# A change to a kernel

A Trainium2 kernel in Tile. Each change is traced through the code before it is run; then its result is given, and at the end why.

## The inputs

From the reference program:

~~~python
D_MODEL = 1024
BATCH = 1
SEQ = 2048
DEPTH = 2
GRID_W = 64
CTX_LEN = 256
D_MIX = 1024
FOUR_GROUPS = 4
FOUR_DIM = 64
D_FOUR = FOUR_GROUPS * FOUR_DIM
NA_HEADS = 6
NA_HEAD_DIM = 64
D_NA = NA_HEADS * NA_HEAD_DIM
NA_KH = 8
NA_KW = 16
GLA_HEADS = 4
GLA_DK = 48
GLA_DV = 96
D_GLA_K = GLA_HEADS * GLA_DK
D_GLA_V = GLA_HEADS * GLA_DV
GLA_RANK = 16
GLA_TAU = 16.0
GLA_CHUNK = 64
ROPE_BASE = 10000.0
EPS = 1e-6
IN_SIZES = (D_FOUR, D_FOUR, D_NA, D_NA, D_NA, D_NA, D_GLA_K, D_GLA_K, D_GLA_V, D_GLA_V, GLA_RANK, GLA_RANK)
D_IN = sum(IN_SIZES)
IN_SPLITS = tuple(int(s) for s in np.cumsum(IN_SIZES)[:-1])
kernel_name = "hybrid_fourier_natten_gla_dit"
_first_inputs = setup_inputs
_narrow_inputs = setup_inputs
~~~

The reference program's inputs, by name, type and shape:

~~~text
x: float32 [1, 2048, 1024]
c: float32 [1, 1024]
ctx: float32 [1, 256, 1024]
c_ctx: float32 [1024]
w_ada: float32 [2, 1024, 3072]
b_ada: float32 [2, 3072]
norm_w: float32 [2, 1024]
w_in: float32 [2, 1024, 3232]
w_four: float32 [2, 256, 256]
rpb: float32 [2, 6, 15, 31]
w_alpha_fwd: float32 [2, 16, 192]
b_alpha_fwd: float32 [2, 192]
w_alpha_bwd: float32 [2, 16, 192]
b_alpha_bwd: float32 [2, 192]
gla_norm_w: float32 [2, 96]
w_out: float32 [2, 1024, 1024]
norm_f: float32 [1024]
~~~

## The kernel

This version passes the check below. Parts that the changes do not touch are left out, as marked.

~~~python
from contextlib import ExitStack
import numpy as np
import concourse.bass as bass
import concourse.tile as tile
from concourse import mybir
from concourse._compat import with_exitstack
F32 = mybir.dt.float32
F32R = mybir.dt.float32r
F16 = mybir.dt.float16
BF16 = mybir.dt.bfloat16
I32 = mybir.dt.int32
AF = mybir.ActivationFunctionType
# ... lines 13 to 18 left out
KB = 8
# ... lines 20 to 62 left out
def body(ctx: ExitStack, tc: tile.TileContext, a, out, dbg=None):
    nc = tc.nc
    V, S, G, TE = nc.vector, nc.scalar, nc.gpsimd, nc.tensor
    def sb(name, bufs=1, side="left"):
# ... lines 67 to 69 left out
    wp = ctx.enter_context(sb("wp", 3))
    ps = ctx.enter_context(tc.tile_pool(name="ps", bufs=2, space=PSUM))
    dr = ctx.enter_context(tc.tile_pool(name="dr", bufs=1, space=DRAM))
    def bank(tag):
        return ps.tile([P, 512], F32, tag=tag, name="b_" + tag)
# ... lines 75 to 94 left out
    def top_a(src, S=S):
        dg = wp.tile([P, P], F32, tag="dg", name="dg", bufs=2)
        S.activation(out=dg, in_=ident, func=AF.Copy, scale=src)
        return dg
    def top_b(dg, te=TE, tag="b"):
        pt = bank(tag)
        te.matmul(out=pt[:, 0:P], lhsT=ones, rhs=dg, start=True, stop=True)
        return pt
    def top_c(dst, pt, V=V):
        V.tensor_reduce(out=dst, in_=pt[:, 0:P], op=ALU.max, axis=AX.X)
    def ada(l, pool):
# ... lines 106 to 108 left out
        def chunk(c, pool=pool):
            v, te = Pin(tc, V), Pin(tc, TE)
# ... lines 111 to 152 left out
        def mod(V=V, S=S, G=G, te=TE, tag="b"):
# ... lines 154 to 161 left out
            mx = pool.tile([P, 4], F32, tag="ada_mx", name="ada_mx", bufs=1)
            V.tensor_reduce(out=mx[:, 0:1], in_=ab, op=ALU.max, axis=AX.XY)
            top_c(mx[:, 1:2], top_b(top_a(mx[:, 0:1], S), te, tag), V)
            V.tensor_scalar(out=xinv[l], in0=mx[:, 1:2], scalar1=1e-30, scalar2=1.0 / BIG, op0=ALU.max, op1=ALU.mult)
            V.reciprocal(out=mx[:, 2:3], in_=xinv[l])
            V.tensor_scalar_mul(modA[l], ra, mx[:, 2:3])
            V.tensor_scalar_mul(modS[l], sc[:, :, 0:8], mx[:, 2:3])
        return chunk, mod, (load_r, mm_r, fin_r)
    def rms(pool, xt, junk, S=S, G=G):
        st = pool.tile([P, 4], F32, tag="rst", name="rst")
        S.activation(out=junk, in_=xt, func=AF.Square, accum_out=st[:, 0:1])
        G.tensor_scalar(out=st[:, 1:2], in0=st[:, 0:1], scalar1=1.0 / DM, scalar2=EPS, op0=ALU.mult, op1=ALU.add)
        G.tensor_tensor(out=st[:, 2:3], in0=st[:, 1:2], in1=neghalf[:, 0:1], op=ALU.pow)
        return st[:, 2:3]
    def put_t(tiles, xh, te=TE):
        t0 = min(tiles) * P
        pts = []
        for g in range(4):
            pt = bank("bc"[g % 2])
            pts.append(pt)
            for q in range(2):
                kb = 2 * g + q
                for t, z in zip(tiles, xh):
                    c0 = q * 256 + t * P - t0
                    te.transpose(out=pt[:, c0:c0 + P], in_=z[:, kb * P:(kb + 1) * P], identity=ident)
        return pts
    def put_e(pool, l, tiles, pts, V=V, S=S, G=G, hook=None):
        w2 = 0 if tiles[0] < NL else 1
        t0 = min(tiles) * P
        for g, pt in enumerate(pts):
            u = pool.tile([P, 2, 256], F32, tag="hu", name="hu", bufs=3)
            for q in range(2):
                kb = 2 * g + q
                src = pt[:, q * 256:(q + 1) * 256]
                if q == 0 or g in PE_A:
                    S.activation(out=u[:, q, :], in_=src, func=AF.Identity, scale=modA[l][:, w2, kb:kb + 1], bias=modS[l][:, w2, kb:kb + 1])
                else:
                    V.tensor_scalar(out=u[:, q, :], in0=src, scalar1=modA[l][:, w2, kb:kb + 1], scalar2=modS[l][:, w2, kb:kb + 1], op0=ALU.mult, op1=ALU.add)
            ks = slice(2 * g, 2 * g + 2)
            V.tensor_copy(hx[:, 0, ks, t0:t0 + 256], u)
            (G if g < 3 else V).tensor_tensor(out=hx[:, 1, ks, t0:t0 + 256], in0=u, in1=hx[:, 0, ks, t0:t0 + 256], op=ALU.subtract)
            if hook:
                hook(g)
    def load_a(l, name, fin=True, pin=False, stage=None):
        off, n = GOFF[name]
        st = stage(KB * n) if stage else wp.tile([P, KB * 256], F32, tag="ws", name="ws", bufs=1)[:, 0:KB * n]
# ... lines 208 to 212 left out
    def sum_a(w, V=V, S=S):
        _, _, st, sm = w
        V.tensor_reduce(out=sm[:, 0:1], in_=st, op=ALU.max, axis=AX.X, apply_absolute_value=True)
        return w, top_a(sm[:, 0:1], S)
    def sum_b(w, dg, te=TE, tag="b"):
        return w, top_b(dg, te, tag)
    def sum_c(w, pt, V=V):
        _, _, st, sm = w
        top_c(sm[:, 1:2], pt, V)
        V.tensor_scalar(out=sm[:, 2:3], in0=sm[:, 1:2], scalar1=1e-30, scalar2=1.0 / BIG, op0=ALU.max, op1=ALU.mult)
        V.reciprocal(out=sm[:, 3:4], in_=sm[:, 2:3])
        return w
    def load_b(l, n, st, sm, pool=None, fin=True, V=V, S=S, go=True):
        w2 = (pool() if pool else wp).tile([P, 2, KB * 256], F16, tag="w2", name="w2", bufs=None if pool is None else 2)
        hi, lo = w2[:, 0, 0:KB * n], w2[:, 1, 0:KB * n]
        def hi_p(i, m):
            z = slice(i * KB * n // m, (i + 1) * KB * n // m)
            S.activation(out=hi[:, z], in_=st[:, z], func=AF.Copy, scale=sm[:, 3:4])
        def lo_p(i, m):
            z = slice(i * KB * n // m, (i + 1) * KB * n // m)
            V.scalar_tensor_tensor(out=lo[:, z], in0=st[:, z], scalar=sm[:, 3:4], in1=hi[:, z], op0=ALU.mult, op1=ALU.subtract)
# ... lines 234 to 241 left out
        w = dict(hi=hi.rearrange("p (k n) -> p k n", n=n), lo=lo.rearrange("p (k n) -> p k n", n=n), inv=sm[:, 4:5], half=sm[:, 5:6], eighth=sm[:, 6:7], qs=sm[:, 7:8], scales=scales, hi_p=hi_p, lo_p=lo_p)
# ... lines 243 to 247 left out
    def proj_tok(po, w, c0, n, t, te=TE, part=(0, 1)):
        i = part[0] * 3 * KB // part[1]
        for k in range(part[0] * KB // part[1], (part[0] + 1) * KB // part[1]):
            for xi, wi in ((0, "hi"), (0, "lo"), (1, "hi")):
                te.matmul(out=po, lhsT=hx[:, xi, k, t * P:(t + 1) * P], rhs=w[wi][:, k, c0:c0 + n], start=(i == 0), stop=(i == 3 * KB - 1))
                i += 1
    def proj_ch(pt, w, c0, t0, n, perm=False, te=TE, part=(0, 1)):
        for k in range(part[0] * KB // part[1], (part[0] + 1) * KB // part[1]):
            for z, (xi, wi) in enumerate(((0, "hi"), (1, "hi"), (0, "lo"))):
# ... lines 257 to 259 left out
                te.matmul(out=pt[:, 0:n], lhsT=w[wi][:, k, c0:c0 + P], rhs=r, start=(k == 0 and z == 0), stop=(k == KB - 1 and z == 2))
# ... lines 261 to 264 left out
    def four_x(ug, b, W, te=TE, s=S):
# ... lines 266 to 270 left out
    def four_g(ug, b, W, te=TE, s=S, v=V, js=(0, 1)):
# ... lines 272 to 280 left out
    def four(l, last, ug, gates, hooks):
        u = ug["u"]
        def hook(n=1):
            for _ in range(n):
                if hooks:
                    hooks.pop(0)()
        with ExitStack() as st:
# ... lines 288 to 299 left out
            for cs in range(2):
                for rt in range(2):
                    pt = bank("a")
                    TE.matmul(out=pt[:, 0:256], lhsT=bd[:, cs, :], rhs=wf[:, rt, :], start=True, stop=True)
# ... lines 304 to 307 left out
            def pq_of(src_c, src_s, ntl, sc):
                for lt in range(ntl):
                    for cs, src in ((0, src_c), (1, src_s)):
                        pt = bank("a")
                        for rt in range(2):
                            TE.matmul(out=pt[:, 0:256], lhsT=src(rt, lt), rhs=Mx[:, cs, rt, :], start=(rt == 0), stop=(rt == 1))
# ... lines 314 to 320 left out
            for nm in ("f1", "f2", "f3"):
# ... lines 322 to 341 left out
                for j in range(2):
                    pa, pb = bank("b"), bank("c")
                    bs = wk.tile([P, 512], F32, tag="bs", name="bs", bufs=1)
                    if ntl == 1:
                        for cs, pt in ((0, pa), (1, pb)):
                            TE.matmul(out=pt[:, 0:q], lhsT=PQ[:, 0, cs, j * P:(j + 1) * P], rhs=tt[:, cs, 0, :], start=True, stop=True)
# ... lines 348 to 352 left out
                    for cs, pt in ((0, pa), (1, pb)):
                        for par in range(2):
                            for i in range(nb):
                                TE.matmul(out=pt[:, par * q2:(par + 1) * q2], lhsT=PQ[:, par * nb + i, cs, j * P:(j + 1) * P], rhs=tt[:, cs, par * nb + i, :], start=(i == 0), stop=(i == nb - 1))
# ... lines 357 to 362 left out
                    G.tensor_tensor(out=u[:, j, h + q:h + q + q2], in0=dm[:, lo2], in1=dm[:, hi2], op=ALU.subtract)
                    V.tensor_tensor(out=u[:, j, Lv - 1:Lv - 1 - q2:-1], in0=bs[:, lo2], in1=bs[:, hi2], op=ALU.add)
                    G.tensor_tensor(out=u[:, j, h + q - 1:h + q2 - 1:-1], in0=bs[:, lo2], in1=bs[:, hi2], op=ALU.subtract)
                Lv = h
            for base, sc in ((0, scl),) + (() if last else ((L, scc),)):
                src = lambda rt, lt: u[:, rt, base + lt * P:base + (lt + 1) * P]
                pq_of(src, src, 2, sc)
                for j in range(2):
                    pa = bank("b")
                    for cs in range(2):
                        for lt in range(2):
                            TE.matmul(out=pa[:, cs * 256:cs * 256 + 129], lhsT=PQ[:, lt, cs, j * P:(j + 1) * P], rhs=tabs["f4"][:, cs, lt, :], start=(lt == 0), stop=(lt == 1))
# ... lines 375 to 380 left out
            for b in ([] if last else [4]) + [0, 1, 2, 3]:
                t0, n = BLOCKS[b]
                for j in range(2):
                    gt = ug["g"][:, j, t0:t0 + n]
                    if b == 4:
                        G.tensor_tensor(out=gt, in0=u[:, j, L:T], in1=gt, op=ALU.mult)
                    else:
                        for step, base, cnt in ((2, 1024 + 256 * b, 256), (4, 512 + 128 * b, 128), (8, 256 + 64 * b, 64), (0, 64 * b, 64)):
# ... lines 389 to 392 left out
                            G.tensor_tensor(out=gt[:, sl], in0=u[:, j, base:base + cnt], in1=gt[:, sl], op=ALU.mult)
                    nc.sync.dma_start(out=mixd[l][b][:, j, :], in_=gt)
    def spread(a_, b_):
        out_ = []
        j = 0
        for i, z in enumerate(a_, 1):
            out_.append(z)
            while j < i * len(b_) // len(a_):
                out_.append(b_[j])
                j += 1
        return out_ + b_[j:]
    def w_steps(l, name, put=None, pool=None, part=None, d=None, pin=False, sc=True, tag="b", lag=1, stage=None):
        d = {} if d is None else d
        v, s, te = Pin(tc, V), Pin(tc, S), Pin(tc, TE)
# ... lines 407 to 425 left out
        def hi(i):
# ... lines 427 to 429 left out
        def lo(i):
            d["o"]["lo_p"](i, 4)
            if i == 3:
                if sc:
                    d["o"]["scales"]()
                put(d["o"])
        def end():
            lo(3)
        end.must = True
        his, los = ([lambda f=f, i=i: f(i) for i in range(4)] for f in (hi, lo))
# ... lines 440 to 444 left out
    def na(l, last, W, side, st):
        with ExitStack() as bst:
# ... lines 447 to 451 left out
            v, s, g, te = (Pin(tc, e) for e in (V, S, G, TE))
# ... lines 453 to 514 left out
            def kv_v(p, b):
# ... lines 516 to 525 left out
                def tr():
# ... lines 527 to 530 left out
                    hi = d["vt"][0].rearrange("p m (a v) -> p m a v", v=64)[:, :, 0:3:2, :]
                    s.copy(out=hi, in_=pv)
                    d["pv"], d["hi"] = pv, hi
                def lo():
                    v.tensor_tensor(out=d["vt"][1].rearrange("p m (a v) -> p m a v", v=64)[:, :, 0:3:2, :], in0=d["pv"], in1=d["hi"], op=ALU.subtract)
                    VT[p, b] = d["vt"]
                return proj("kv", p, 1, b, b < 4, fin), [tr, lo]
# ... lines 538 to 540 left out
            def load_tm(p, b):
                for h in range(2):
                    if b == 0:
                        TMi[p, h] = t = ek.tile([P, TMW], BF16, tag=f"TMi{h}", name="tmi")
                        G.dma_start(out=t, in_=a["tm"][l, 2 * p + h, :, 0:TMW])
                    TMe[p, b, h] = t = ek.tile([P, 1024], BF16, tag=f"TMe{h}", name="tme")
                    z = TMW + (1024 if b == 3 else 0)
                    G.dma_start(out=t, in_=a["tm"][l, 2 * p + h, :, z:z + 1024])
# ... lines 549 to 564 left out
            def st_m(p, b):
# ... lines 566 to 577 left out
                def rowmax(h, tt):
# ... lines 579 to 604 left out
                    else:
# ... lines 606 to 616 left out
                        else:
                            m2 = 64 * n2 + 256
                            te.matmul(out=pm[:, 0:n1 * 64], lhsT=lq, rhs=kr(kb, ro, n1), start=True, stop=True)
                            te.matmul(out=pm2[:, 64 * n2:m2], lhsT=lq, rhs=kc, start=True, stop=True)
                            te.matmul(out=pm2[:, 0:64 * n2], lhsT=lq, rhs=kr(kb + 1, 0, n2), start=True, stop=True)
                            top(0, pm, n1 * 64, tab[:, 256:c1])
                            top(1, pm2, m2, tab[:, c1:TMW])
# ... lines 624 to 666 left out
            def packs(p, b, d):
                t0, nq = BLOCKS[b]
                res = []
                for h in range(2):
                    lst = [("c", cc) for cc in range(2)]
                    if b < 4:
                        pk_ = [[]]
                        tot = 0
                        for i in range(8):
# ... lines 676 to 679 left out
                            if tot + len(rows) * 40 > 512:
                                pk_.append([])
                                tot = 0
                            pk_[-1].append((i, rows[0], len(rows)))
                            tot += len(rows) * 40
                        lst += [(hf, z) for hf in range(2) for z in pk_]
                    res += [dict(p=p, b=b, h=h, t0=t0, nq=nq, kind=k, arg=z, first=j == 0, last=j == len(lst) - 1, d=d) for j, (k, z) in enumerate(lst)]
                return res
            def score(c):
# ... lines 689 to 708 left out
                hf = c["kind"]
# ... lines 710 to 712 left out
                for (i, q0, nr) in c["arg"]:
                    R = 4 * i
                    kblk, ro = divmod(R, 8)
                    s_mm(pst[:, pos:pos + nr * 40], kblk, hf * 256 + ro * 32, q0 - 8 * b, nr, 24 * hf)
                    lay.append((i, q0, nr, pos))
                    pos += nr * 40
                for (i, q0, nr, p0) in lay:
                    R = 4 * i
                    q = q0
                    while q < q0 + nr:
# ... lines 723 to 732 left out
                        v.scalar_tensor_tensor(out=pt[:, c0:c0 + m * 40], in0=pst[:, c0:c0 + m * 40], scalar=sc[p][:, 0:1], in1=TS[:, hf, s0 * 40:(s0 + m) * 40], op0=ALU.mult, op1=ALU.add)
                        q += m
                return lambda: exp(pt, pos)
            def value(c):
# ... lines 737 to 749 left out
                else:
                    hf = c["kind"]
                    for li, (i, q0, nr, p0) in enumerate(c["lay"]):
                        ov = lambda r: po[r, (q0 - 8 * b) * 64:(q0 - 8 * b + nr) * 64].rearrange("p (r c) -> p r c", c=64)[:, :, 24 * hf:24 * hf + 40]
                        mm(i // 2, 2 * hf + i % 2, p0, nr * 40, ov, False, c["last"] and li == len(c["lay"]) - 1)
# ... lines 755 to 763 left out
            def fill(i):
# ... lines 765 to 767 left out
                seq, late = [], []
                mark = {}
                def push(x, cost=1.3):
                    nonlocal late
                    for z in x:
                        seq.append((cost, z))
                        if late:
                            seq.append((0.0, late[0]))
                            late = late[1:]
                vs, trs = [], []
                ms, fs = [], []
                pre_, scl = [], []
                if i + 1 < len(units):
                    np_, nb_ = units[i + 1]
                    if nb_ == 0:
                        pre_.append(lambda: load_tm(np_, 0))
                        pre_.append(lambda: set_sc(np_))
                        scl = scale_tm(np_, 0)
                    if b == 1:
                        pre_.append(lambda: load_tm(p, 3))
# ... lines 788 to 790 left out
                    late = y
                    mark["q"] = len(seq) + 2
                    ms, fs = st_m(np_, nb_)
                if b == 0:
                    pre_.append(lambda: set_gsc(p))
# ... lines 796 to 800 left out
                for z in kvs:
                    x, y = kv_k(*z)
                    push(x)
                    late = y
                for z in kvs:
# ... lines 806 to 808 left out
                    late = y
# ... lines 810 to 821 left out
                for q, (w_, z) in enumerate(seq):
                    f = fe * at / we if q < ne else fe + (1 - fe) * (at - we) / (tot - we)
                    pos.append(f)
                    ev.append((f, z))
# ... lines 826 to 832 left out
                if ms:
                    m = len(ms) // 2
# ... lines 835 to 841 left out
                    ev += zip(ts, ms)
# ... lines 843 to 849 left out
                for z, gp in zip(sd, gaps):
                    ev.append((at, z))
# ... lines 852 to 872 left out
            ms, fs = st_m(*units[0])
            w_ = v1[:1] + t0_ + v1[1:] + t1_
            run(scale_tm(0, 0))
            run((spread(ms, w_) if len(ms) >= len(w_) else spread(w_, ms)) + fs)
# ... lines 877 to 882 left out
            def flush():
                if pend:
                    pend.pop()()
            for i, (p, b) in enumerate(units):
# ... lines 887 to 890 left out
                for z in fill(i):
# ... lines 892 to 897 left out
                    if j + D < len(flat):
                        pend.append(score(flat[j + D]))
# ... lines 900 to 916 left out
    def gla_pre(l, st, wk, c, nxt):
        v, s, g, te = (Pin(tc, e) for e in (V, S, G, TE))
# ... lines 919 to 953 left out
        va = w_steps(l, "gva", c["W"].append, pool=lambda: c["kp"])
        vb = w_steps(l, "gvb", c["W"].append, pool=lambda: c["kp"], stage=lambda n: c["st"].tile([P, n], F32, name="ws2"))
# ... lines 956 to 980 left out
    def gla(l, last, W1, W2, pre, p2done, na_tail, nst):
        order2 = list(range((NL if last else NT) - 1, -1, -1))
        pre["tmp"].close()
        with ExitStack() as st:
            with ExitStack() as st1_:
# ... lines 986 to 994 left out
                for i in range(2):
                    G.memset(lgP[i], 0.0)
                    G.memset(QK[i], 0.0)
# ... lines 998 to 1082 left out
                def qkT(it):
# ... lines 1084 to 1087 left out
                    for i in range(2):
# ... lines 1089 to 1093 left out
                        s_["T"].append(qt)
# ... lines 1095 to 1131 left out
                def oin(it):
                    s_ = st_.pop(it)
# ... lines 1134 to 1141 left out
                v, s, g, te = (Pin(tc, e) for e in (V, S, G, TE))
# ... lines 1143 to 1160 left out
                for i in range(2):
                    ATm.append(kpb.tile([P, 2, 512], F32, name=f"ATm{i}"))
# ... lines 1163 to 1165 left out
                for it in range(NT):
# ... lines 1167 to 1198 left out
                    if it == 3:
                        W5.append(load_b(*wst, V=v, S=s))
            with ExitStack() as st2_:
                (wo, wo_fetch, wo_hi, wo_lo), (fetch, prep, prepb, prep2, prep3) = p2done()
# ... lines 1203 to 1262 left out
                for i, t in enumerate(order2 + [None]):
# ... lines 1264 to 1274 left out
                    if i in (9, 13):
                        pp[-1] = prep3(*pp[-1], V=v)
                    if i in (7, 11):
                        pp.append(prep(*pf.pop(0), V=v, S=s))
# ... lines 1279 to 1282 left out
                        nb_ += 1
                    cur = None
                    if t is not None:
                        cur = dict(t=t, gt=wk.tile([P, 384], F32, tag="gt", name="gt", bufs=3), qt=nxt[0], ot=nxt[1])
                        gate(cur, 0)
                        if i + 1 < n2:
                            nxt = load2(order2[i + 1])
                    if i in (5, 6, 14):
                        pf.append(fetch(order2[min(i - 5, 2)]))
                    if cur:
                        gate2(cur, 0)
                        gate(cur, 1)
                        inter(cur)
                    if pend2:
                        store(pend2)
                    if i % 4 in (1, 2) and i < 16:
                        wo_hi(i // 4, i % 4 - 1, s)
                    if i in (8, 12):
                        pp[-1] = prep2(*prepb(*pp[-1], te=te), V=v, S=s)
                    pend2, pend = pend, cur
                norm2(pend2)
                done = out_mm(wo, *pp.pop(0), te=te)
                store(pend2)
        return dict(w=wo, fetch=fetch, prep=prep, prepb=prepb, prep2=prep2, prep3=prep3, ready=pp[0], mx=pf[0], done=done)
    def wo_scale(l, c):
        sm = wosc[l]
        v, s, te = Pin(tc, V), Pin(tc, S), Pin(tc, TE)
        d = {}
        @dma_step
        def s0():
            d["w"] = st = wp.tile([P, KB * 256], F32, tag="ws", name="ws", bufs=1)
            nc.sync.dma_start(out=st.rearrange("p (a n) -> p a n", a=2), in_=a["w_out"][l, 2 * c * P:(2 * c + 2) * P, :].rearrange("(a p) n -> p a n", p=P))
        def s1():
            z = 1 if c else 0
            v.tensor_reduce(out=sm[:, z:z + 1], in_=d["w"], op=ALU.max, axis=AX.X, apply_absolute_value=True)
            if c:
                v.tensor_tensor(out=sm[:, 0:1], in0=sm[:, 0:1], in1=sm[:, 1:2], op=ALU.max)
            if c == 3:
                d["dg"] = top_a(sm[:, 0:1], s)
        def s1b():
            d["pt"] = top_b(d["dg"], te)
        def s2():
            top_c(sm[:, 1:2], d["pt"], v)
            v.tensor_scalar(out=sm[:, 2:3], in0=sm[:, 1:2], scalar1=1e-30, scalar2=1.0 / BIG, op0=ALU.max, op1=ALU.mult)
            v.reciprocal(out=sm[:, 3:4], in_=sm[:, 2:3])
        return [s0, s1] + ([lambda: None, lambda: None, s1b, s2] if c == 3 else [])
    def load_wo(l, pool):
        sm = wosc[l]
        w = pool.tile([P, 2, KB, DM], F16, name="wo")
        st = {}
        def fetch(c):
            st[c] = wp.tile([P, KB * 256], F32, tag="ws", name="ws", bufs=1)
            nc.sync.dma_start(out=st[c].rearrange("p (a n) -> p a n", a=2), in_=a["w_out"][l, 2 * c * P:(2 * c + 2) * P, :].rearrange("(a p) n -> p a n", p=P))
        def hi(c, q, s):
            s.activation(out=w[:, 0, 2 * c + q, :], in_=st[c][:, q * 1024:(q + 1) * 1024], func=AF.Copy, scale=sm[:, 3:4])
        def lo(c, q, v):
            v.scalar_tensor_tensor(out=w[:, 1, 2 * c + q, :], in0=st[c][:, q * 1024:(q + 1) * 1024], scalar=sm[:, 3:4], in1=w[:, 0, 2 * c + q, :], op0=ALU.mult, op1=ALU.subtract)
        return w, fetch, hi, lo
    def out_prep(l, pool):
        sm = wosc[l]
        def fetch(t):
            mx = pool.tile([P, KB, P], F32, tag="mx", name="mx", bufs=2)
            nc.sync.dma_start(out=mx, in_=mix_tile(l, t))
            return t, mx
        def prep(t, mx, V=V, S=S):
            ms = wp.tile([P, 8], F32, tag="ms", name="ms", bufs=4)
            V.tensor_reduce(out=ms[:, 0:1], in_=mx, op=ALU.max, axis=AX.XY, apply_absolute_value=True)
            return t, mx, ms, top_a(ms[:, 0:1], S)
        def prepb(t, mx, ms, dg, te=TE):
            return t, mx, ms, top_b(dg, te)
        def prep2(t, mx, ms, pt, V=V, S=S):
            top_c(ms[:, 1:2], pt, V)
            V.tensor_scalar(out=ms[:, 2:3], in0=ms[:, 1:2], scalar1=1e-30, scalar2=1.0 / BIG, op0=ALU.max, op1=ALU.mult)
            V.reciprocal(out=ms[:, 3:4], in_=ms[:, 2:3])
            V.tensor_tensor(out=ms[:, 4:5], in0=ms[:, 2:3], in1=sm[:, 2:3], op=ALU.mult)
            m2 = pool.tile([P, 2, KB, P], F16, tag="m2", name="m2", bufs=2)
            mxf = mx.rearrange("p k t -> p (k t)")
            S.activation(out=m2[:, 0].rearrange("p k t -> p (k t)"), in_=mxf, func=AF.Copy, scale=ms[:, 3:4])
            return t, mxf, ms, m2
        def prep3(t, mxf, ms, m2, V=V):
# ... lines 1363 to 1376 stand in the diff
            kp = st.enter_context(sb("ok", 1, "right"))
            wk = st.enter_context(sb("owk", 2, "right"))
            gts = kp.tile([P, 2, DM], F32, name="gts")
            nc.sync.dma_start(out=gts.rearrange("p a n -> p (a n)"), in_=gated[l].rearrange("a b -> (a b)").unsqueeze(0).to_broadcast([P, 2 * DM]))
            if last:
                nf = kp.tile([P, DM], F32, name="nf")
                nc.sync.dma_start(out=nf, in_=a["norm_f"][0:1, :].to_broadcast([P, DM]))
            held = []
            v, s, g, te = (Pin(tc, e) for e in (V, S, G, TE))
            def fetch_x(t):
                xt = wk.tile([P, DM], F32, tag="xt", name="xt", bufs=4 if last else 3)
                nc.sync.dma_start(out=xt, in_=xin(t))
                return xt
            def evac(t, ms, pts, xt):
                gi = 0 if t < NL else 1
                fast = last and t == 0
                xn = wk.tile([P, DM], F32, tag="xn", name="xn", bufs=3)
                sp = wk.tile([P, 4], F32, tag="sp", name="sp")
                for hf in range(2):
                    sl = slice(hf * 512, (hf + 1) * 512)
                    v.scalar_tensor_tensor(out=xn[:, sl], in0=pts[hf], scalar=ms[:, 4:5], in1=gts[:, gi, sl], op0=ALU.mult, op1=ALU.mult)
                    (v if fast else g).tensor_tensor(out=xn[:, sl], in0=xn[:, sl], in1=xt[:, sl], op=ALU.add)
                    if fast:
                        s.activation(out=xt[:, sl], in_=xn[:, sl], func=AF.Square, accum_out=sp[:, hf:hf + 1])
                        v.tensor_tensor(out=xn[:, sl], in0=xn[:, sl], in1=nf[:, sl], op=ALU.mult)
                if not last:
                    nc.sync.dma_start(out=xres[t * P:(t + 1) * P, :], in_=xn)
                return t, xt, xn, sp
            def finish(t, xt, xn, sp):
                if last and t == 0:
                    g.tensor_tensor(out=sp[:, 2:3], in0=sp[:, 0:1], in1=sp[:, 1:2], op=ALU.add)
                    g.tensor_scalar(out=sp[:, 2:3], in0=sp[:, 2:3], scalar1=1.0 / DM, scalar2=EPS, op0=ALU.mult, op1=ALU.add)
                    g.tensor_tensor(out=sp[:, 3:4], in0=sp[:, 2:3], in1=neghalf[:, 0:1], op=ALU.pow)
                    r = sp[:, 3:4]
                else:
                    r = rms(wk, xn, xt, S=s, G=g)
                if not last:
                    xh = wk.tile([P, DM], F32, tag="xh", name="xh")
                    v.tensor_scalar_mul(xh, xn, r)
                    held.append((t, xh))
                elif t == 0:
                    v.tensor_scalar_mul(xt[:, 0:512], xn[:, 0:512], r)
                    s.activation(out=xt[:, 512:DM], in_=xn[:, 512:DM], func=AF.Copy, scale=r)
                    for sl in (slice(0, 512), slice(512, DM)):
                        nc.sync.dma_start(out=out[t * P:(t + 1) * P, sl], in_=xt[:, sl])
# ... lines 1422 to 1456 stand in the diff
        return xres[t * P:(t + 1) * P, :]
    fst = {0: ExitStack()}
    ug = {}
    with sb("s0", 2, "right") as s0:
        ast = ExitStack()
        ah = ast.enter_context(sb("ah", 2))
        ccol = s0.tile([P, KB, 2], F32, name="ccol", bufs=1)
        nc.sync.dma_start(out=ccol, in_=a["cc"])
        th = s0.tile([P, KB, 2], F32, name="th", bufs=1)
        S.activation(out=th, in_=ccol, func=AF.Tanh, scale=0.5)
        V.scalar_tensor_tensor(out=sil, in0=th, scalar=1.0, in1=ccol, op0=ALU.add, op1=ALU.mult)
        V.tensor_scalar_mul(sil, sil, 0.5)
        bc = s0.tile([P, 16], F32, name="bc", bufs=1)
        nc.sync.dma_start(out=bc, in_=a["bcol"])
        v, s, g, te = (Pin(tc, e) for e in (V, S, G, TE))
        W0 = {}
        wx = w_steps(0, "fx", lambda w: W0.__setitem__("x", w), pin=True, sc=False, tag="pj")
        wg = w_steps(0, "fg", lambda w: W0.__setitem__("g", w), pin=True, tag="pj")
        def step(z, n=1):
            for _ in range(n):
                if z:
                    z.pop(0)()
        chunk0, mod, (load_r, mm_r, fin_r) = ada(0, s0)
        pairs = list(range(NT - 2, -1, -2))
        xs, rs, ra = {}, {}, {}
        def fetch(i):
            if i < len(pairs):
                xs[i] = xt = s0.tile([P, 2, DM], F32, tag="xt", name="xt", bufs=3)
                for q in range(2):
                    tc.keep_in_program_order(nc.sync.dma_start(out=xt[:, q, :], in_=xin0(pairs[i] + q)))
        def norm_a(i):
            if i < len(pairs):
                junk = s0.tile([P, DM], BF16, tag="junk", name="junk", bufs=1)
                rs[i] = [rms(s0, xs[i][:, q, :], junk, S=s, G=g) for q in range(2)]
        def norm_b(i):
            if i < len(pairs):
                for q in range(2):
                    v.tensor_scalar_mul(xs[i][:, q, :], xs[i][:, q, :], rs[i][q])
        def put_a(i):
            if i < len(pairs):
                ra[i] = put_t([pairs[i], pairs[i] + 1], [xs[i][:, q, :] for q in range(2)], te=te)
        def put_b(i):
            def hook(k):
                if k == 0:
                    norm_b(i + 1)
                step(wg, 2)
            norm_a(i + 1)
            put_e(s0, 0, [pairs[i], pairs[i] + 1], ra[i], V=v, S=s, G=g, hook=hook)
            fetch(i + 3)
        pts = []
        fetch(0)
        step(wx)
        ws = [load_r(c, ah) for c in range(4)]
        norm_a(0)
        norm_b(0)
        put_a(0)
        for c in range(8):
            if c + 4 < 8:
                ws.append(load_r(c + 4, ah))
            pts.append(mm_r(ws[c], te))
            if c:
                fin_r(c - 1, s0, pts[c - 1], bc, te, v, s)
            step(wx, 2)
        fetch(1)
        step(wg)
        fetch(2)
        step(wx, 99)
        Wx = W0["x"]
        fin_r(7, s0, pts[7], bc, te, v, s)
        ast.close()
        ug[0] = four_pool(fst[0])
        mod(v, s, g, te, "pj")
        Wx["scales"]()
        norm_a(1)
        norm_b(1)
        put_e(s0, 0, [pairs[0], pairs[0] + 1], ra[0], V=v, S=s, G=g, hook=lambda k: step(wg, 2))
        fetch(3)
        for n, (f, b) in enumerate(((0, 4), (1, 4), (0, 3), (1, 3), (0, 2), (1, 2), (0, 1), (1, 1), (0, 0)), 1):
            if n < len(pairs):
                put_a(n)
# ... lines 1537 to 1541 left out
    for l in range(2):
# ... lines 1543 to 1556 left out
        hooks = ([] if last else w_steps(l, "kv0", store(W, ("kv", 0)))) + w_steps(l, "qg0", store(W, ("qg", 0)))
        four(l, last, ug[0], gates, hooks)
# ... lines 1559 to 1561 left out
        if not last:
            chunk, mod, _ = ada(1, wp)
            jobs += [chunk(c) for c in range(8)] + [[lambda: mod(Pin(tc, V), Pin(tc, S), Pin(tc, G), Pin(tc, TE))]]
# ... lines 1565 to 1568 left out
        def side(p, b, wk):
# ... lines 1570 to 1577 left out
            for _ in range(njobs[b]):
                if jobs:
                    res += jobs.pop(0)
# ... lines 1581 to 1591 left out
        def next_w(n, i):
# ... lines 1593 to 1596 left out
            elif i == 2:
                nw[n] = sum_c(*sum_b(*nw[n], te=Pin(tc, TE)), V=v)
            else:
                nw[n] = load_b(*nw[n], V=v, S=s)
        hooks = [] if last else [lambda n=n, i=i: next_w(n, i) for n in ("fx", "fg", "kv0") for i in range(4)]
# ... lines 1602 to 1608 left out
        outproj(l, last, xin1 if l else xin0, hooks=hooks, mid=mid, **op)
# ... lines 1610 to 1670 left out
def _bias_index():
# ... lines 1672 to 1682 left out
    def ts_rows():
        rows = []
        for d in range(11):
            rows.append((16, 16 + d - 3))
        for i in range(2):
            for q in range(4):
                rows.append((4 * i, q))
        for i in (6, 7):
            for q in (29, 30, 31):
                rows.append((4 * i, q))
# ... lines 1693 to 1696 left out
    for hf in range(2):
        qc = (0 if hf == 0 else 24) + np.arange(40)
        for n, (R, qr) in enumerate(ts_rows()):
            ts[:, hf, n, :] = cell(qr, qc[None, :], (R + kr_)[:, None], (hf * 32 + kc_)[:, None], False)
# ... lines 1701 to 1711 left out
def layout(i):
# ... lines 1713 to 1722 left out
    wi = i["w_in"].reshape(2, KB, P, -1)
    o["w_in"] = np.concatenate([wi[:, :, :, idx[n]].transpose(0, 2, 1, 3).reshape(2, P, KB * w) for n, w in GROUPS], axis=2)
# ... lines 1725 to 1750 left out
~~~

## The check

Each version is built for the chip and then run in the instruction-level simulator with its race detector on. The run must end, and the outputs must be finite and agree with the reference within bounds. A version can fail by a data race, a semaphore race, a deadlock, NaN or inf, wrong values, a read of memory that it has not written, or a refusal by the build. The simulator fills memory that was never written with NaN and refuses most reads of bytes that still belong to an earlier tile. Tile gives a tile its slot at its first write; tiles of one tag take their slots in the order in which the code first writes them, while other ready work may be reordered; a deadlock over slots is found when the kernel is built. The race detector takes semaphore waits and drains, with what follows from them, as order. Queue order serves between TensorE's matmuls and transposes, except in the row-tile case below; on another engine it does not order a compute instruction's write after an earlier compute instruction's read, whatever the distance. It also counts as data races, when nothing orders them, two engines on one PSUM bank and 32-partition quadrant, reads included; two matmuls from different row tiles of one tiling mode into one bank and quadrant; and two Pool instructions in which different Q7 cores both read or both write the same 16 partitions, the cores being counted from each operand's start partition. A wait on an engine's compute instruction covers its earlier compute instructions. Most reads of SBUF or PSUM bytes last written under another tensor's name are refused, padding included.

## Change 1, to the kernel above

~~~diff
--- before.py
+++ after.py
@@ -1363,14 +1363,19 @@
             V.scalar_tensor_tensor(out=m2[:, 1].rearrange("p k t -> p (k t)"), in0=mxf, scalar=ms[:, 3:4], in1=m2[:, 0].rearrange("p k t -> p (k t)"), op0=ALU.mult, op1=ALU.subtract)
             return t, ms, m2
         return fetch, prep, prepb, prep2, prep3
-    def out_mm(w, t, ms, m2, te=TE):
+    def out_mm(w, t, ms, m2, te=TE, parts=0):
         pts = [bank("pj"), bank("a")]
         n = 3 * KB
         terms = [(k, mi, wi) for k in range(KB) for mi, wi in ((0, 0), (0, 1), (1, 0))]
         order = [(i, hf) for i in range(n) for hf in range(2)] if t else [(i, hf) for hf in range(2) for i in range(n)]
-        for i, hf in order:
-            k, mi, wi = terms[i]
-            te.matmul(out=pts[hf], lhsT=m2[:, mi, k, :], rhs=w[:, wi, k, hf * 512:(hf + 1) * 512], start=(i == 0), stop=(i == n - 1))
+        def some(lo, hi):
+            for i, hf in order[lo:hi]:
+                k, mi, wi = terms[i]
+                te.matmul(out=pts[hf], lhsT=m2[:, mi, k, :], rhs=w[:, wi, k, hf * 512:(hf + 1) * 512], start=(i == 0), stop=(i == n - 1))
+        if parts:
+            cuts = [2 * n * z // parts for z in range(parts + 1)]
+            return (t, ms, pts), [lambda z=z: some(*cuts[z:z + 2]) for z in range(parts)]
+        some(0, 2 * n)
         return t, ms, pts
     def outproj(l, last, xin, w, hooks, mid, fetch, prep, prepb, prep2, prep3, ready, mx, done):
         with ExitStack() as st:
@@ -1422,35 +1427,51 @@
                 else:
                     v.scalar_tensor_tensor(out=xt, in0=xn, scalar=r, in1=nf, op0=ALU.mult, op1=ALU.mult)
                     nc.sync.dma_start(out=out[t * P:(t + 1) * P, :], in_=xt)
-            def put():
+            def turn():
                 if len(held) == 2:
                     tiles = [z[0] for z in held]
-                    put_e(wk, l + 1, tiles, put_t(tiles, [z[1] for z in held], te=te), V=v, S=s, G=g)
+                    r = tiles, put_t(tiles, [z[1] for z in held], te=te)
                     held.clear()
+                    return r
+            def put(r):
+                if r:
+                    put_e(wk, l + 1, *r, V=v, S=s, G=g)
             ready = [ready]
-            prev = None
+            prev = late = None
             for t in range(done[0], -1, -1):
                 xt = fetch_x(t)
-                cur = out_mm(w, *ready.pop(0), te=te) if prev else done
+                cur, parts = out_mm(w, *ready.pop(0), te=te, parts=3) if prev else (done, [])
+                for f in parts[0:1]:
+                    f()
+                turned = turn()
+                for f in parts[1:2]:
+                    f()
                 if prev:
                     prev = evac(*prev)
+                if late:
+                    ready.append(prep3(*late, V=v))
+                    late = None
                 if t > 1:
                     z = prep(*mx, V=v, S=s)
-                    if t > 2:
-                        mx = fetch(t - 3)
+                if t > 2:
+                    mx = fetch(t - 3)
                 if prev:
                     finish(*prev)
-                if t > 1:
-                    z = prep2(*prepb(*z, te=te), V=v, S=s)
+                put(turned)
                 if hooks and t < done[0] and t % 4:
                     hooks.pop(0)()
-                put()
                 if t > 1:
-                    ready.append(prep3(*z, V=v))
+                    z = prepb(*z, te=te)
+                for f in parts[2:]:
+                    f()
+                if t > 1:
+                    late = prep2(*z, V=v, S=s)
                 prev = *cur, xt
             mid()
+            turned = turn()
             finish(*evac(*prev))
-            put()
+            put(turned)
+            put(turn())
     def xin0(t):
         return a["x"][t * P:(t + 1) * P, :] if t < NL else a["ctx"][(t - NL) * P:(t - NL + 1) * P, :]
     def xin1(t):
~~~

### Trace

1. The diff, hunk by hunk.
- Hunk 1: `out_mm` gains `parts`. It still takes `bank("pj")` and `bank("a")` up front, but returns three closures that write the 48 matmuls later.
- Hunk 2a: `put()` splits into `turn()`, which runs `put_t` (four PSUM tiles, tags b, c, b, c), and `put(r)`, which runs `put_e` (tag `hu`, writes `hx`).
- Hunk 2b: the loop order becomes part 0, `turn`, part 1, `evac`, late `prep3`, `prep`, `fetch` (tag `mx`, bufs 2), `finish` (tag `xh`), `put`, hook, `prepb` (tag b), part 2, `prep2` (tag `m2`, bufs 2).
- Hunk 2c: the tail becomes `mid`, `turn`, `finish(evac)`, `put`, `put(turn())`.

2. Matmul split. n = 24, so `cuts` = [0, 16, 32, 48], and every index of `order` is issued once.
- For t > 0, part 0 holds i = 0..7 for both halves, with `start=(i == 0)`.
- For t = 0, part 0 holds hf 0 with i = 0..15, and hf 1 starts at index 24, in part 1.
- The transposes and the `top_b` matmul between parts write tags b and c. The pj and a tiles are live then, and two live tiles do not share a bank. The Trainium skill, "PSUM — Partial Sum Buffer", states that a first matmul clears written-bits only in its own bank, so both groups keep accumulating.
- `evac` of these tiles runs one trip later, after part 2 has been written.

3. The `ready` queue, with T0 = `done[0]`. On entry `ready` holds tile T0−1 and `mx` holds tile T0−2.
- Trip T0: `cur = done`. `prep` runs on tile T0−2, `fetch(T0−3)` follows, and `late` = prep2 of T0−2.
- Trip T0−1: pops T0−1, then `prep3(late)` appends T0−2.
- Trip T0−2: pops T0−2, which was appended one trip earlier.
- Trip 2: prepares tile 0 and sets `late`. Trip 1 pops tile 1 and appends tile 0. Trip 0 pops tile 0.
- No pop meets an empty list. `t > 2` implies `t > 1`, so the un-nested `fetch` runs on the same trips as before.

4. Tag `m2`, 2 slots. `prep2` at the end of trip t writes m2(t−2) and needs the slot of m2(t). The last readers of m2(t) are part 2 of trip t, written just above it. m2(t−1) holds the other slot until trip t−1. The lo half of m2(t−2) is written by `prep3` in trip t−1 and first read in trip t−2. Both halves precede their readers.

5. Tag `mx`, 2 slots. In trip t, `fetch(t−3)` needs a slot while mx(t−2) is live.
- The previous holder is mx(t−1). Its last reader is the late `prep3`, which stands above `prep` and `fetch` in trip t.
- At trip T0, tile T0−1 was already finished in `gla`.
- That late `prep3` is what frees the slot.
- `ms` (4 slots): ms(t+1) is read by `evac` before `prep` writes ms(t−2). ms(t), ms(t−1) and ms(t−2) are then live, which is 3 of 4.

6. Tags pj and a, 2 slots each. Part 0 of trip t needs the slot of pts(t+2), which `evac` read in trip t+1. pts(t+1) is read later in trip t from the other slot. This matches the earlier slot use.

7. `held` and tag `xh`, 2 slots by `sb("owk", 2, "right")`, for the non-last layer. SEQ 2048 + CTX 256 gives 18 tiles. The first entry of `order2` is NT−1 = 17; the lines that form `pp` are left out.
- Trip 16 finishes tile 17 and trip 15 finishes tile 16.
- Trip 14: `turn` sees 2 entries, transposes them and clears `held`. `finish(15)` then needs an `xh` slot, and the transposes that read both slots were written earlier.
- `turn` always precedes `finish`, so `held` never reaches 3.
- Turns fall on trips 14, 12, …, 0. Trip 0 turns (3, 2) and finishes tile 1.
- Tail: the first `turn()` sees 1 entry and returns None. `finish` adds tile 0, and `put(turn())` handles (1, 0).
- All nine pairs are written, and `w2` from `tiles[0]` is unchanged. On the last layer `held` stays empty.

8. Tags b and c, 2 slots each. Does anything take a b or c slot between `turn` and `put`, when all four slots are held?
- Between them stand part 1 (pj, a), `evac`, `prep3`, `prep`, `fetch` and `finish`. `prep` calls only `top_a`, which writes SBUF tag `dg`.
- `prepb` and the hook (`sum_b`, tag b) both stand after `put(turned)`. Their matmul waits for `put_e` group 0 to release a slot.
- `put_e` depends on ScalarE, VectorE and GpSimd work whose TensorE inputs (the transposes, the previous trip's matmuls) come earlier in program order, so no cycle forms there.

9. The hook next to `prepb`. Order on a hook trip: the hook's `top_b` takes a b slot, and its `top_c` in `sum_c` reads it within the same hook. `prepb` takes the other slot, part 2 follows, and `top_c` in `prep2` reads it. The next `turn` needs two b slots, and both readers were written in an earlier trip. Every b tile is first written in the order of its `bank()` call.

10. Tag `dg`, 2 slots. `prep` writes a `dg`, and its reader `prepb` now stands after the hook.
- The hook steps i = 0, 1 are left out. The printed `sum_a` returns a `dg` that `sum_b` reads at step i = 2, a later hook trip.
- Run: trip A has prep dg P1, hook dg H, and `prepb` reads P1, so 2 are live. Trip B has prep dg P2 in the slot of P1, with H still live. The hook reads H and `prepb` reads P2.
- A skipped hook trip (`t % 4 == 0`) keeps H live one trip longer, while P tiles cycle in the other slot, each read within its trip.
- Tile hands out slots from the free pool, so the peak is 2 of 2.

11. The tail around `mid()`. Its body is left out. The printed loop leaves no b or c tile pending at `mid()`, because `put(turned)` of trip 0 and `turn()` sit on either side of it. Pair (1, 0) of `hx` is written after `mid()` both before and after the change. Pair (3, 2) moves from trip 1 to trip 0 and is still ahead of `mid()`.

12. Engines and space. No operand is new. The transposes write PSUM from TensorE, and `put_e` reads the banks from ScalarE and VectorE under Tile's same-bank serialisation. No pool or tag changes size. The hook now follows `put_e` instead of preceding it. Its printed steps touch weight tiles, not `hx`.

13. Weighing. Values are preserved: the same 48 matmuls per tile and the same nine pairs. The riskiest new access is `prepb`'s `bank("b")` while `turn` holds all four b/c slots. It is closed by `put(turned)` standing above the hook and above `z = prepb(*z, te=te)`. The next risk is the `mx` slot, closed by the late `prep3`, its last reader. `dg` runs at its limit but does not exceed it. The remaining risk is a slot deadlock through the unprinted hook steps. The forecast is a pass.

Verdict before the run: it passes the check (chance of passing: 82 in 100).

### Result

The version passed the check. It also gave the right result on a Trainium2 chip.

## Why change 1 passed

A near version deadlocked:

~~~text
DeadlockException: Deadlock detected!
Tile ws_15535 (needed by I-15536, InstDMACopy from kernel.py::208) is waiting for a slot of tag 'ws' (without tag= or offset=, a tile's tag is its name) of pool 'wp' (bufs=1); all of that tag's slots are held by ws_14658.
Tile hu_14988 (needed by I-14989, InstActivation from kernel.py::60) is waiting for a slot of tag 'hu' (without tag= or offset=, a tile's tag is its name) of pool 'owk' (bufs=3); all of that tag's slots are held by hu_14973, hu_14978, hu_14983.
Tile b_b_14962 (needed by I-14963, InstMatmult from kernel.py::60) is waiting for a slot of tag 'b' of pool 'ps' (bufs=2); all of that tag's slots are held by b_b_14914, b_b_14924.
[cut]
~~~

From that version to this one:

~~~diff
--- before.py
+++ after.py
@@ -1456,9 +1456,9 @@
                 if t > 2:
                     mx = fetch(t - 3)
-                if hooks and t < done[0] and t % 4:
-                    hooks.pop(0)()
                 if prev:
                     finish(*prev)
                 put(turned)
+                if hooks and t < done[0] and t % 4:
+                    hooks.pop(0)()
                 if t > 1:
                     z = prepb(*z, te=te)
~~~

The tight spot is PSUM tag `b`, which has two slots (`ps`, bufs=2). `turn()` fills both through `bank("bc"[g % 2])`, and only `put(turned)` frees them.

The near version ran `hooks.pop(0)()` between the two. The hook step `sum_c(*sum_b(...))` calls `top_b`, which asks for a third `b` tile. With `done[0]` = 17 (not fully printed), the hooks fall on trips 15, 14, 13, 11, 10, 9, 7, 6, 5, 3, 2, 1. Step `i == 2` falls on 13, 7 and 2, and only trip 2 also turns.

The message fits: b_b_14962 waits on b_b_14914 and b_b_14924, and the `hu` tiles have later numbers. Likely `top_c` waits for that matmul ahead of `put_e`'s VectorE work in pinned order (`Pin` is left out). The VectorE readers of the `b` tiles then never run, the three `hu` tiles that ScalarE first wrote keep their slots, and hu_14988 waits. The `ws` wait is likely downstream, since `load_b` follows `sum_c`. The deadlock was found at build, so nothing reached a chip.

The rule is inferred from the code and the message: where program order is pinned, no new tile of a full tag may stand ahead of the readers that free it when that order makes those readers wait for work that depends on the new tile. `put(turned)` above the hook keeps the rule. In the original kernel the hook preceded `put()`, which held both transposes and readers.

The trace in hindsight. Step 8 decided it: it asked what takes a `b` or `c` slot between `turn` and `put`, and found the hook and `prepb` below `put(turned)`. One remark in step 7 is false: the lines that fill `pp` are printed (`pf.append(fetch(order2[min(i - 5, 2)]))`, `pp.append(prep(*pf.pop(0), V=v, S=s))`, `pp.pop(0)`), and they make `done[0]` the first entry of `order2`. Step 13 named `prepb` as the riskiest access; the near run shows the hook's `top_b` breaking, closed by the same line. Steps 7, 10 and 11 rested on left-out lines: the value of `NT`, hook steps 0 and 1, and `mid()`. The clean build settles the slot doubts over `dg`, `mx` and the unprinted hook steps, and the chip run confirms the values.

To carry over. When a change separates PSUM writers from their readers so that all slots of a tag stay held, list every call in between, hooks and callbacks included, that allocates that tag. Run the trip numbers to see whether such a call meets a trip where the slots are full.
